# A change to a kernel

A Trainium2 kernel in raw Bass. Each change is traced through the code before it is run; then its result is given, and at the end why.

## The inputs

From the reference program:

~~~python
D_MODEL = 1024
BATCH = 1
SEQ = 512
DEPTH = 2
DEC_BATCH = 1
DEC_SEQ = 64
PAST_LEN = 512
F32 = jnp.float32
CHUNK = 64
N_EVEN = (DEPTH + 1) // 2
N_ODD = DEPTH // 2
EPS = 1e-6
A_HEADS = 4
A_DK = D_MODEL // A_HEADS
A_DV = D_MODEL // A_HEADS
A_QK = A_HEADS * A_DK
A_W = A_HEADS * A_DV
B_HEADS = 4
B_DK = D_MODEL // B_HEADS
B_DV = D_MODEL // B_HEADS
B_QK = B_HEADS * B_DK
B_W = B_HEADS * B_DV
ROPE_BASE = 10000.0
C_HEADS = 4
C_DK = D_MODEL // 2 // C_HEADS
C_DV = D_MODEL // C_HEADS
C_QK = C_HEADS * C_DK
C_W = C_HEADS * C_DV
C_RANK = 16
C_TAU = 16.0
D_DK = 128
D_DV = 128
D_HEADS = D_MODEL // D_DK
D_QK = D_HEADS * D_DK
D_W = D_HEADS * D_DV
CONV_W = 4
CONV_CH = 2 * D_QK + D_W
EVEN_IN = 2 * A_QK + 2 * A_W + 2 * B_QK + B_W + A_W + B_W + 2 * A_HEADS
ODD_IN = 2 * C_QK + C_W + C_RANK + 2 * D_QK + D_W + 2 * D_HEADS + C_W + D_W
kernel_name = 'hybrid_stream_mlstm_ret_gla_gdn'
~~~

The reference program's inputs, by name, type and shape:

~~~text
x_prompt: float32 [1, 512, 1024]
x_sample: float32 [1, 64, 1024]
c_prompt: float32 [1, 1024]
c_sample: float32 [1, 1024]
state_mlstm_C: float32 [1, 1, 4, 256, 256]
state_mlstm_n: float32 [1, 1, 4, 256]
state_mlstm_m: float32 [1, 1, 4]
state_ret: float32 [1, 1, 4, 256, 256]
state_gla: float32 [1, 1, 4, 128, 256]
state_gdn: float32 [1, 1, 8, 128, 128]
cache_gdn_conv: float32 [1, 1, 3, 3072]
w_ada: float32 [2, 1024, 3072]
b_ada: float32 [2, 3072]
g_pre: float32 [2, 1024]
g_post: float32 [2, 1024]
w_in_even: float32 [1, 1024, 9224]
b_if_even: float32 [1, 8]
g_head_even: float32 [1, 2048]
w_out_even: float32 [1, 2048, 1024]
w_in_odd: float32 [1, 1024, 7200]
w_a2: float32 [1, 16, 512]
b_a2: float32 [1, 512]
conv_w: float32 [1, 4, 3072]
a_log: float32 [1, 8]
dt_bias: float32 [1, 8]
g_head_odd: float32 [1, 2048]
w_out_odd: float32 [1, 2048, 1024]
~~~

## The kernel

This version passes the check below. Parts that the changes do not touch are left out, as marked.

~~~python
from contextlib import ExitStack
import numpy as np
import concourse.bass as bass
from concourse import mybir
F32 = mybir.dt.float32
F32R = mybir.dt.float32r
U32 = mybir.dt.uint32
ACT = mybir.ActivationFunctionType
ALU = mybir.AluOpType
AX = mybir.AxisListType
P = 128
D = 1024
KT = D // P
SEQ, DEC = 512, 64
TOK = SEQ + DEC
HALF = TOK // 2
PT = SEQ // P
T = PT + 1
EPS = 1e-6
NEG = -1e30
EVEN_H, GLA_H, GDN_H = 4, 4, 8
RANK = 16
LEVELS = (2, 8, 32)
COND = [0] * PT + [1]
# ... lines 25 to 50 left out
    where, at = {}, 0
# ... lines 52 to 57 left out
        self.sem, self.per, self.first = sem, per, first
    def done(self, turn, k):
        return self.sem, turn * self.per + (self.first + k + 1)
    def before(self, turn, k):
        return self.sem, turn * self.per + (self.first + k)
# ... lines 63 to 103 left out
        last = pe.matmul(out, a, b, start=(n == 0), stop=(n == len(pairs) - 1))
# ... lines 105 to 109 left out
def log_sigmoid(act, dve, x, a, b, out, S, turn=0):
# ... lines 111 to 117 left out
    act.activation(b, a, ACT.Exp, scale=-1.0).then_inc(S["exp"].sem, 1)
# ... lines 119 to 126 left out
        name, self.at = FIRST_TILES[phase]
# ... lines 128 to 144 left out
class Front:
    def __init__(self, nc, ph, M, IN, ada_at):
# ... lines 147 to 174 left out
        self.high, self.tmp_ready, self.low, self.pair = f("hT_high", KT), f("hT_value", 2 * KT), f("hT_low", KT), f("hT_pair", 2)
        self.wg_hi, self.wg_lo, self.gates_psum = f("w_gates_high"), f("w_gates_low"), f("gates_psum_first", 2)
# ... lines 177 to 187 left out
    def sp_ada(self, sp, b):
        c0 = (b % 2) * D + (b // 2) * 512
        for j in range(2):
            src = self.IN["w_ada"][0, j * 512:(j + 1) * 512, c0:c0 + 512].rearrange("(k p) n -> p k n", p=P)
# ... lines 192 to 197 left out
    def act(self, act, high_qk):
        M, IN, PS = self.M, self.IN, self.M["ps"]
        vec, conv = self.vec, self.conv_rows
        for src, at, n in ((IN["c_prompt"][0], 0, 8), (IN["c_sample"][0], 8, 8), (IN["g_pre"].rearrange("l n -> (l n)"), 16, 16),
                           (IN["g_head_even"][0], 32, 16), (IN["g_head_odd"][0], 48, 16), (IN["b_a2"][0], 64, 4),
                           (IN["b_ada"].rearrange("l n -> (l n)"), 68, 48)):
            act.dma_start(vec[at:at + n, :], src.rearrange("(r c) -> r c", c=P)).then_inc(self.rows_loaded.sem, 16)
        for src, at, n in ((IN["conv_w"][0].rearrange("j n -> (j n)"), 0, 96), (IN["g_post"].rearrange("l n -> (l n)"), 96, 16)):
# ... lines 206 to 215 left out
        for t in range(T):
# ... lines 217 to 223 left out
            if t == 1:
                act.wait_ge(*self.vec_copied.done(0, 1))
                act.activation(self.tc, M["vec"][:, 0:16], ACT.Tanh, scale=0.5).then_inc(self.tanh_done.sem, 1)
# ... lines 227 to 229 left out
        for g in range(2):
# ... lines 231 to 239 left out
            for k in range(4 * g, 4 * g + 4):
                for m, at in ((0, slice(0, SEQ)), (1, slice(SEQ, TOK))):
                    last = act.activation(M["hT_high"][:, k, at], self.xnT[:, k, at], ACT.Identity,
                                          bias=M["modT"][:, 0, k, m:m + 1], scale=M["modT"][:, 0, KT + k, m:m + 1])
# ... lines 244 to 247 left out
    def pool(self, pool):
# ... lines 249 to 258 left out
        pool.tensor_copy(M["hT_pair"][:, :, 0:DEC], M["hT_high"][:, :, SEQ:TOK]).then_inc(self.pair.sem, 1)
        pool.wait_ge(*self.low.done(0, KT - 1))
        pool.tensor_copy(M["hT_pair"][:, :, DEC:P], M["hT_low"][:, :, SEQ:TOK]).then_inc(self.pair.sem, 1)
    def pe(self, pe):
        M, PS = self.M, self.M["ps"]
# ... lines 264 to 298 left out
    def pe_projections(self, pe, w, qk_psum):
        M, PS = self.M, self.M["ps"]
# ... lines 301 to 303 left out
        for k in range(KT):
            pe.wait_ge(*self.low.done(0, k))
            first, last = k == 0, k == KT - 1
            for half in range(2):
# ... lines 308 to 311 left out
                if last:
                    g.then_inc(self.gates_psum.sem, 1)
                    q.then_inc(qk_psum.sem, 1)
    def dve(self, dve, low_qk):
        M, PS, vec = self.M, self.M["ps"], self.M["vec"]
# ... lines 317 to 343 left out
        for b in range(4):
# ... lines 345 to 351 left out
            scale = M["modT"][:, 0, KT + k0:KT + k0 + 4, :]
            dve.tensor_tensor(scale, self.columns(b), both(76), ALU.add).then_inc(self.scale_step.sem, 1)
            dve.wait_ge(*self.scale_step.done(0, b // 2))
            dve.tensor_tensor(scale, scale, both(16), ALU.mult).then_inc(self.mod_ready.sem, 1)
# ... lines 356 to 372 left out
class MemoryGates:
# ... lines 374 to 382 left out
        self.S = {n: s("gate_ls_" + n) for n in ("abs", "exp", "plus", "log")}
# ... lines 384 to 406 left out
    def act_take(self, act):
        act.wait_ge(*self.loaded.done(0, 47))
        for half in range(2):
            act.wait_ge(*self.front.gates_psum.done(0, half))
# ... lines 411 to 420 left out
    def act_exp(self, act):
        act.wait_ge(*self.S["abs"].done(0, 0))
        act.activation(self.b, self.a, ACT.Exp, scale=-1.0).then_inc(self.S["exp"].sem, 1)
# ... lines 424 to 461 left out
        M, H, PS = self.M, EVEN_H, self.M["ps"]
# ... lines 463 to 471 left out
    def dve_columns(self, dve):
        M, H, bank, col, bro, arg = self.M, EVEN_H, self.M["ps"][5], self.col, self.bro, self.arg
        dve.wait_ge(*self.cols_psum.done(0, 0))
        dve.wait_ge(*self.cleared.done(0, 1))
        src = bank[:, 0:3 * T * H].rearrange("p (n t h) -> p n t h", n=3, t=T)
        dve.tensor_copy(col[:, :, 0:PT, :], src[:, :, 0:PT, :]).then_inc(self.columns.sem, 1)
        dve.tensor_copy(col[0:DEC, :, PT, :], src[0:DEC, :, PT, :]).then_inc(self.columns.sem, 1)
        dve.tensor_copy(bro[:].rearrange("p n t h -> p (n t h)"), bank[:, 3 * T * H:5 * T * H]).then_inc(self.columns.sem, 1)
# ... lines 480 to 494 left out
class LaterModulation:
    def __init__(self, ph, M, IN, kind, acc, more, more_free):
        self.M, self.IN, self.kind, self.acc, self.more_free = M, IN, kind, acc, more_free
# ... lines 498 to 503 left out
    def sp_load(self, sp, h, first):
        w = self.IN["w_ada"]
        for k in range(4) if first else range(4, KT):
            at = slice(k * P, (k + 1) * P)
            if self.kind == "B":
                src = w[1, at, bass.ds(h * 512 + D, 512)]
            elif isinstance(h, int):
                c0 = 2 * D if h == 0 else 2 * D + 512
                src = w[0, at, c0:c0 + 512]
# ... lines 513 to 540 left out
    def dve_take(self, dve, h):
        M = self.M
        if self.kind == "B":
            out = M["later"][:, bass.ds(h + 4, 1)]
        elif isinstance(h, int):
# ... lines 546 to 574 left out
class DeltaGates:
# ... lines 576 to 603 left out
    def act_exp(self, act):
# ... lines 605 to 607 left out
        act.activation(self.tb[:], self.ta[:], ACT.Exp, scale=-1.0).then_inc(self.exp_ready.sem, 1)
# ... lines 609 to 635 left out
    def pe_columns(self, pe):
        M, H, bank = self.M, self.H, self.M["ps"][5]
        pe.wait_ge(self.rows_ready.sem, 1)
        for n, r in enumerate((self.grow[:, 0, :], self.gi[:, 1, :])):
            for t in range(T):
                at = (n * T + t) * H
                pe.transpose(bank[0:rows(t), at:at + H], r[:, cols(t)], M.c("ident", H, H))
        pe.matmul(bank[:, 2 * T * H:3 * T * H], M.c("ones", H), self.ge_rows[:].rearrange("p t h -> p (t h)"),
                  start=True, stop=True).then_inc(self.cols_psum.sem, 1)
    def dve_columns(self, dve):
        M, H, bank, col, bro, arg = self.M, self.H, self.M["ps"][5], self.col, self.bro, self.arg
        dve.wait_ge(self.cols_psum.sem, 1)
        dve.wait_ge(self.cleared.sem, 1)
        src = bank[:, 0:2 * T * H].rearrange("p (n t h) -> p n t h", n=2, t=T)
        dve.tensor_copy(col[:, :, 0:PT, :], src[:, :, 0:PT, :])
        dve.tensor_copy(col[0:DEC, :, PT, :], src[0:DEC, :, PT, :])
        dve.tensor_copy(bro[:].rearrange("p t h -> p (t h)"), bank[:, 2 * T * H:3 * T * H]).then_inc(self.step.sem, 1)
# ... lines 653 to 666 left out
        self.sem = nc.alloc_semaphore(f"{ph.name}_{name}")
        ph.counters.append(self)
def heads(nc, M, IN, OUT, kind):
    H, DV = 4, 256
    DT = {"A": 2, "B": 2, "C": 1}[kind]
    NV = DV + 1 if kind == "A" else DV
    NG = 2 * DV if kind == "A" else DV
# ... lines 674 to 677 left out
    q0, k0, v0 = {"A": (0, D, 2 * D), "B": (4 * D, 5 * D, 6 * D), "C": (0, 512, D)}[kind]
    gates0 = {"A": [3 * D, 7 * D], "B": [8 * D], "C": [5 * D + 32]}[kind]
    S_in = IN[{"A": "state_mlstm_C", "B": "state_ret", "C": "state_gla"}[kind]][0, 0]
    pS = OUT[{"A": "pC", "B": "pret", "C": "pgla"}[kind]][0, 0]
    sS = OUT[{"A": "sC", "B": "sret", "C": "sgla"}[kind]][0, 0]
    g_col = {"A": 32, "B": 40, "C": 48}[kind]
    g_row = {"A": 0, "B": 8, "C": 0}[kind]
    ms_scale = 1.0 / (4 * DV) if kind == "A" else 1.0 / DV
    QS = (P if kind == "C" else DV) ** -0.5
    PS = M["ps"]
    with Phase(nc, M, {"A": "mlstm", "B": "retention", "C": "gla"}[kind], first=1) as ph:
# ... lines 689 to 691 left out
        lead = 0 if kind == "B" else 1
# ... lines 693 to 698 left out
        vh, vl = (sb(n, [P, KT, NG + DV], F32R) for n in ("w_v_high", "w_v_low"))
# ... lines 700 to 703 left out
        if kind in "AB":
            acc = sb("later_sum", [P, 2, 512]) if kind == "B" else M.gT[0][:].rearrange("p a t -> p (a t)")[
                :, 14 * TOK:14 * TOK + D].rearrange("p (m c) -> p m c", m=2)
            more = sb("later_ring", [P, 2, 512]) if kind == "B" else M.gT[0][:].rearrange("p a t -> p (a t)")[
                :, 12 * TOK:12 * TOK + D].rearrange("p (m c) -> p m c", m=2)
            later = LaterModulation(ph, M, IN, kind, acc, more, front.ada_psum if kind == "A" else None)
        qk = sb("qkT", [P, CT, TOK]) if kind == "B" else M["gT"][:, 8:8 + CT, :]
        v = sb("v", [P, NV])
        th = sb("tanh", [P, NG])
        zs = sb("z_silu", [P, DV])
        sT = sb("scores", [P, P])
        kw = sb("k_weighted", [P, DT * P])
        num_a, num, g = sb("intra", [P, NV]), sb("num", [P, NV]), sb("g", [P, DV])
        hg = sb("h_gated", [P, DV]) if kind == "A" else None
        gs = sb("sample_gates", [DEC, NG])
        sq = sb("squares", [P, DV])
        sm = sb("small", [P, 8])
        St = [sb("state_prompt", [P, DT, NV]), sb("state_sample", [P, DT, NV])] if kind == "C" else [x[:, :, 0:NV] for x in M["states"]]
        if kind == "A":
            E, arg = sb("E", [P, P]), sb("E_arg", [P, P])
            logit_ready, decay_ready = sig("logit_ready", T), sig("decay_ready", T)
        if kind in "BC":
            raw = sb("qkT_raw", [P, CT, TOK]) if kind == "B" else M["gT"][:, 12:12 + CT, :]
        if kind == "B":
            ra, rb = M["negM"][:, 0, :], M["negM"][:, 1, :]
        if kind == "C":
            wa = sb("w_a2", [RANK, P])
            la, lb, lc, bT = (sb(n, [P, TOK]) for n in ("ls_x", "ls_a", "ls_b", "cum_a"))
            ends = sb("block_ends", [P, 3, T])
            eend = sb("block_exps", [P, 3, T])
            Sc = sb("state_scaled", [P, DV])
            nS = sb("state_new", [P, DV])
            wal = sig("w_a2_loaded", 16)
            Lg = {n: sig("ls_" + n) for n in ("abs", "exp", "plus", "log")}
            shifted, exps, b_ready = sig("b_shifted"), sig("b_exps", 3), sig("b_ready")
            sc_ready, nS_ready = sig("state_scaled_ready", PT), led("state_new_ready", T)
        first = FirstLoads(ph, M, IN, {"A": "retention", "B": "output0", "C": "gdn"}[kind])
        NC = (NG + DV) // P
        after = {"A": (0, 2, 2, 4, 4, 6), "B": (0, 2, 4, 6), "C": (1, 2, 3, 4)}[kind]
        wql = [sig(f"w_qk_loaded{i}", 16 * CT // 2) for i in range(2)]
        wvl = [sig(f"w_v_loaded{i}", 16 * NC // 2) for i in range(2)]
        qk_high, qk_low, v_high, v_low = sig("w_qk_split_high", CT), sig("w_qk_split_low", CT), sig("w_v_split_high", NC), led("w_v_split_low", NC)
        sl = sig("state_loaded", 32 if kind == "A" else 16)
        p_st, s_st = led("prompt_state_stored", 32 if kind == "A" else 16), led("sample_state_stored", 32 if kind == "A" else 16)
        qk_psum, qk_copied, qk_ready = sig("qk_psum", NP, lead=NP), led("qk_copied", NP), sig("qk_ready")
        filled = sig("filled")
        gates_psum, tanh_done, scores_psum, scores_ready, nums_psum, squared, mean_ready, rstd_ready = (sig(n, T) for n in (
            "gates_psum", "tanh_done", "scores_psum", "scores_ready", "nums_psum", "squared", "mean_ready", "rstd_ready"))
        (gates_used, v_psum, v_copied, kw_ready, intra_copied, state_psum, state_ready, g_ready, gT_psum, gT_copied) = (
            led(n, T) for n in ("gates_used", "v_psum", "v_copied", "kw_ready", "intra_copied", "state_psum", "state_ready",
                                "g_ready", "gT_psum", "gT_copied"))
        num_ready = led("num_ready", PT)
        v_half, gates_half, gates_summed = sig("sample_v_half"), sig("sample_gates_half"), sig("sample_gates_summed")
        if kind == "A":
            den, hg_ready = sig("den_step", 4 * T), led("h_gated_ready", T)
        NL = {"A": 0, "B": 11, "C": 5}[kind]
# ... lines 760 to 765 stand in the diff
            else:
                eng.wait_ge(*qk_psum.done(h - 1, NA + 2 * (CT - 2 + ct) + 1))
        def high_qk(act, h, ct):
            if h is None:
                return
            act.wait_ge(*wql[ct % 2].done(h, 16 * (ct // 2) + 15))
            qk_slot_free(act, h, ct)
            act.activation(qkh[:, ct % 2], rqk[:, ct % 2], ACT.Copy).then_inc(qk_high.sem, 1)
        def low_qk(dve, h, ct):
            if h is None:
                return
            dve.wait_ge(*qk_high.done(h, ct))
            qk_slot_free(dve, h, ct)
            dve.tensor_tensor(qkl[:, ct % 2], rqk[:, ct % 2], qkh[:, ct % 2].bitcast(F32), ALU.subtract).then_inc(qk_low.sem, 1)
        def high_v(act, h, c):
            if c < 2:
                act.wait_ge(*v_psum.before(h, 0))
            act.wait_ge(*wvl[c % 2].done(h, 16 * (c // 2) + 15))
            act.activation(vh[:, :, c * P:(c + 1) * P], rv[:, c % 2], ACT.Copy).then_inc(v_high.sem, 1)
        def low_v(dve, h, c):
            if c < 2:
                dve.wait_ge(*v_psum.before(h, 0))
            dve.wait_ge(*v_high.done(h, c))
            dve.tensor_tensor(vl[:, :, c * P:(c + 1) * P], rv[:, c % 2], vh[:, :, c * P:(c + 1) * P].bitcast(F32), ALU.subtract
                              ).then_inc(v_low.sem, 1)
        with nc.Block() as block:
            @block.sync
            def _(sp):
                def load_qk(h, ct):
                    c0 = q0 + ct * P if ct < DT else k0 + (ct - DT) * P
                    sp.dma_start(rqk[:, ct % 2], w_in[:, :, bass.ds(h * (DT * P) + c0, P)]).then_inc(wql[ct % 2].sem, 16)
                def load_v(h, c):
                    c0 = (gates0 + [v0])[c // 2] + c % 2 * P
                    sp.wait_ge(*(v_low.done(h, c - 2) if c >= 2 else v_low.before(h, 0)))
                    sp.dma_start(rv[:, c % 2], w_in[:, :, bass.ds(h * DV + c0, P)]).then_inc(wvl[c % 2].sem, 16)
                def turn(h, ahead):
                    early = 2 if kind != "A" and isinstance(h, int) and h == 0 else 0
                    if kind == "C":
# ... lines 804 to 820 left out
                    if kind != "A" and isinstance(h, int) and h == 0:
                        store_gates(M, sp, 0 if kind == "B" else 1)
# ... lines 823 to 849 left out
                if kind == "B":
# ... lines 851 to 855 left out
                if kind == "B":
# ... lines 857 to 869 left out
                        pool.tensor_scalar(sm[0:R, 4:5], sm[0:R, 3:4], ms_scale, EPS, ALU.mult, ALU.add).then_inc(mean_ready.sem, 1)
                        pool.wait_ge(*mean_ready.done(h, t))
                        pool.tensor_tensor(sm[0:R, 5:6], sm[0:R, 4:5], M.c("half", R), ALU.pow).then_inc(rstd_ready.sem, 1)
                if kind == "A":
                    ph.clear_done(front.first_signals)
            @block.tensor
            def _(pe):
                def turn_g(h, t):
                    pe.wait_ge(*g_ready.done(h, t))
                    pe.wait_ge(*gT_copied.before(h, t))
                    pe.sem_inc(M.passed, 1)
                    R = rows(t)
                    for d in range(2):
                        last = pe.transpose(PS[7][:, d * P:d * P + R], g[0:R, d * P:(d + 1) * P], M.c("ident", R, R))
                    if later and t == PT - 1:
                        later.pe_total(pe, h)
                    last.then_inc(gT_psum.sem, 1)
                def turn(h, previous):
                    pe.wait_ge(*(nS_ready if kind == "C" else state_ready).before(h, 0))
                    if kind == "C":
                        pe.wait_ge(*wal.done(h, 15))
                        for n in range(2):
                            pe.wait_ge(*qk_copied.before(h, 0))
                            pe.matmul(PS[n][:, 0:HALF], wa[:], M["a1T"][0:RANK, n * HALF:(n + 1) * HALF],
                                      start=True, stop=True).then_inc(qk_psum.sem, 1)
                        if previous is not None:
                            turn_g(previous, T - 1)
                    for ct in range(CT):
                        pe.wait_ge(*qk_low.done(h, ct))
                        if kind == "A" and previous is None and ct == 0:
                            front.pe_projections(pe, (qkh[:, 0], qkl[:, 0]), qk_psum)
                            continue
                        for half in range(2):
                            n = NA + 2 * ct + half
                            pe.wait_ge(*(qk_copied.done(h, n - 2) if n >= 2 else qk_copied.before(h, 0)))
                            to = slice(half * HALF, (half + 1) * HALF)
                            for k in range(KT):
                                last = split_matmul(pe, PS[half][:, 0:HALF], (qkh[:, ct % 2, k, :], qkl[:, ct % 2, k, :]),
                                                    (M["hT_high"][:, k, to], M["hT_low"][:, k, to]), k == 0, k == KT - 1)
# ... lines 909 to 922 stand in the diff
                        return last
                    def project_gates(t):
                        pe.wait_ge(*gates_used.before(h, t))
# ... lines 926 to 932 stand in the diff
                            pe.wait_ge(*v_low.done(h, NG // P - 1))
                        if t == 0:
                            project_gates(t)
                            pe.wait_ge(*v_low.done(h, NC - 1))
                            project_v(t)
# ... lines 938 to 951 stand in the diff
                            pe.wait_ge(*(sl.done(h, sl.per - 1) if t == PT else state_ready.before(h, t)))
                            matmul_chain(pe, PS[5][0:R, 0:NV], [(qk[:, d, cs], St[t // PT][:, d, :]) for d in range(DT)])
                        pe.wait_ge(*scores_ready.done(h, t))
                        pe.wait_ge(*v_copied.done(h, t))
                        pe.wait_ge(*intra_copied.before(h, t))
                        pairs = [(sT[0:R, 0:R], v[0:R, :])]
                        if t and kind == "C":
                            pe.wait_ge(*sc_ready.done(h, t - 1))
                            pairs.append((qk[:, 0, cs], Sc[:]))
                        pe.sem_inc(M.passed, 1)
                        matmul_chain(pe, PS[6][0:R, 0:NV], pairs).then_inc(nums_psum.sem, 1)
                        pe.wait_ge(*kw_ready.done(h, t))
                        pe.wait_ge(*(nS_ready if kind == "C" else state_ready).before(h, t))
                        pe.sem_inc(M.passed, 1)
                        for d in range(DT):
                            last = pe.matmul(PS[d][:, 0:NV], kw[0:R, d * P:(d + 1) * P], v[0:R, :], start=True, stop=True)
                        last.then_inc(state_psum.sem, 1)
                        if t:
                            turn_g(h, t - 1)
                if kind == "A":
                    front.pe(pe)
                turn(0, None)
                if kind == "C":
                    turn(1, 0)
                    chain.pe_columns(pe)
                with pe.Fori(2 if kind == "C" else 1, H) as h:
                    turn(h, h - 1)
                turn_g(H - 1, T - 1)
            @block.scalar
            def _(act):
                def turn(h, ahead, gates=False):
                    for n in range(NP):
                        ct, half = (n - NA) // 2, n % 2
                        act.wait_ge(*qk_psum.done(h, n))
                        to = slice(half * HALF, (half + 1) * HALF)
                        if n < NA:
                            act.sem_inc(M.passed, 1)
                            act.activation(la[:, to], PS[half][:, 0:HALF], ACT.Identity, bias=M["vec"][:, bass.ds(h + 64, 1)]
                                           ).then_inc(qk_copied.sem, 1)
                            if n == NA - 1:
                                log_sigmoid(act, None, None, lb[:], lc[:], None, Lg, h)
                        else:
                            scale = QS if (ct >= DT) == (kind == "A") else 1.0
                            act.activation((qk if kind == "A" else raw)[:, ct, to], PS[half][:, 0:HALF], ACT.Copy,
                                           scale=scale).then_inc(qk_copied.sem, 1)
                        if kind == "C" and n == NA + 1:
                            act.wait_ge(*shifted.done(h, 0))
                            act.activation(lb[:], la[:], ACT.Exp).then_inc(exps.sem, 1)
                            act.activation(lc[:], la[:], ACT.Exp, scale=-1.0).then_inc(exps.sem, 1)
                            act.activation(eend[:], ends[:], ACT.Exp).then_inc(exps.sem, 1)
                        if half == 1 and 2 <= ct + 2 < CT:
                            high_qk(act, h, ct + 2)
                        for c in range(NC):
                            if after[c] == n:
                                high_v(act, h, c)
                        if kind == "A" and gates and 1 <= n <= 3:
                            (chain.act_take, chain.act_exp, chain.act_log)[n - 1](act)
                        if n == NP - 2:
                            act.wait_ge(*s_st.before(h, 0))
                            if kind == "B":
                                act.wait_ge(M.states_stored, 64)
                            src = S_in[bass.ds(h, 1)].rearrange("a (d p) v -> p (a d) v", p=P)
                            act.dma_start(St[1][:, :, 0:DV], src).then_inc(sl.sem, 16)
                            if kind == "A":
                                n_in = IN["state_mlstm_n"][0, 0][bass.ds(h, 1)].rearrange("a (d p b) -> p (a d) b", p=P, b=1)
                                act.dma_start(St[1][:, :, DV:NV], n_in, allow_slow_non_contiguous=True).then_inc(sl.sem, 16)
                    if kind == "A" and gates:
                        chain.act_columns(act)
                    for t in range(T):
                        R = rows(t)
                        if kind == "A":
# ... lines 1023 to 1041 stand in the diff
                        act.wait_ge(*nums_psum.done(h, t))
                        act.wait_ge(*g_ready.before(h, t))
                        act.activation(num_a[0:R, :], PS[6][0:R, 0:NV], ACT.Copy).then_inc(intra_copied.sem, 1)
                        if kind == "A":
                            act.wait_ge(*hg_ready.done(h, t))
                        elif kind == "B" and t:
                            act.wait_ge(*num_ready.done(h, t - 1))
                        else:
                            act.wait_ge(*intra_copied.done(h, t))
                        src = hg if kind == "A" else (num if kind == "B" and t else num_a)
                        act.activation(sq[0:R, :], src[0:R, 0:DV], ACT.Square, accum_out=sm[0:R, 3:4]).then_inc(squared.sem, 1)
                        if t in (1, 2):
                            high_qk(act, ahead, t - 1)
                            if ahead is None and kind in "AC":
                                qk_slot_free(act, H, t - 1)
                                first.act_split(act, qkh, t - 1)
                        if kind == "C" and gates and t < 3:
                            (chain.act_take, chain.act_exp, chain.act_log)[t](act)
                        if t >= PT - 1:
                            i = t - PT + 1
                            act.wait_ge(*state_ready.done(h, t))
                            st = M.states_stored if kind == "A" and ahead is None else (p_st, s_st)[i].sem
                            act.dma_start((pS, sS)[i][bass.ds(h, 1)].rearrange("a (d p) v -> p (a d) v", p=P),
                                           St[i][:, :, 0:DV]).then_inc(st, 16)
                            if kind == "A":
                                n_out = OUT[("pn", "sn")[i]][0, 0][bass.ds(h, 1)].rearrange("a (d p b) -> p (a d) b", p=P, b=1)
                                act.dma_start(n_out, St[i][:, :, DV:NV], allow_slow_non_contiguous=True).then_inc(st, 16)
                if kind == "A":
                    front.act(act, lambda ct: high_qk(act, 0, ct))
                elif kind == "B":
                    act.sem_inc(qk_high.sem, 2)
                else:
                    for ct in range(2):
                        high_qk(act, 0, ct)
                if lead:
                    turn(0, 1, True)
                if kind == "C":
                    turn(1, 2)
                    chain.act_args(act)
# ... lines 1081 to 1084 left out
            def _(dve):
                if kind == "A":
                    dve.memset(v[:, DV:NV], 1.0).then_inc(filled.sem, 1)
# ... lines 1088 to 1090 left out
                def turn(h, ahead, gates=False):
# ... lines 1092 to 1111 left out
                    elif kind == "B":
# ... lines 1113 to 1134 left out
                    elif kind == "C":
# ... lines 1136 to 1147 left out
                            dve.tensor_copy(ends[:, 0, t:t + 1], bT[:, mid:mid + 1])
                            dve.tensor_copy(ends[:, 2, t:t + 1], bT[:, end:end + 1])
                            last = dve.tensor_scalar(ends[:, 1, t:t + 1], bT[:, end:end + 1], bT[:, mid:mid + 1], None, ALU.subtract)
                        link(last)
                        for t in range(T):
                            last = dve.tensor_scalar(la[:, cols(t)], bT[:, cols(t)], ends[:, 0, t:t + 1], None, ALU.subtract)
                        last.then_inc(shifted.sem, 1)
                        dve.wait_ge(*exps.done(h, 2))
                        dve.wait_ge(*qk_copied.done(h, NA + 1))
                        link(dve.tensor_tensor(qk[:, 0, :], raw[:, 0, :], lb[:], ALU.mult))
                        for c in range(2, NC):
                            low_v(dve, h, c)
                        dve.wait_ge(*qk_copied.done(h, NP - 1))
                        dve.tensor_tensor(qk[:, 1, :], raw[:, 1, :], lc[:], ALU.mult).then_inc(qk_ready.sem, 1)
                    for t in range(T):
                        R, cs = rows(t), cols(t)
                        S = St[t // PT]
                        u = h + t * H
                        if kind == "A":
                            dve.scalar_tensor_tensor(arg[0:R, 0:R], M["negM"][0:R, bass.ds(h, 1), cs].rearrange("p a t -> p (a t)"),
                                                     M["ucol"][0:R, t, bass.ds(h, 1)], M.c("neg_causal", R)[:, 0:R],
                                                     ALU.add, ALU.add).then_inc(logit_ready.sem, 1)
                            dve.wait_ge(*decay_ready.done(h, t))
                        dve.wait_ge(*scores_psum.done(h, t))
                        if kind == "C":
                            dve.sem_inc(M.passed, 1)
                            dve.copy_predicated(sT[0:R, 0:R], M.c("mask", R)[:, 0:R].bitcast(U32), PS[4][0:R, 0:R]).then_inc(scores_ready.sem, 1)
                            dve.tensor_copy(kw[0:R, :], PS[4][0:R, P:2 * P]).then_inc(kw_ready.sem, 1)
                        else:
                            if kind == "A":
                                by, kc = E[0:R, 0:R], M["mcols"][0:R, 1, t, bass.ds(h, 1)]
                            else:
                                by = M["const"][0:R, bass.ds(h * P + M.at["decay"][0], R)]
                                kc = M["const"][0:R, bass.ds(h + M.at["k_decay"][0] + H * (t // PT), 1)]
                            dve.tensor_tensor(sT[0:R, 0:R], PS[4][0:R, 0:R], by, ALU.mult).then_inc(scores_ready.sem, 1)
                            dve.tensor_scalar(kw[0:R, :], PS[4][0:R, P:(1 + DT) * P], kc, None, ALU.mult).then_inc(kw_ready.sem, 1)
                        if kind == "C" and t == PT:
                            dve.wait_ge(*sl.done(h, sl.per - 1))
                            dve.wait_ge(*state_ready.before(h, t))
# ... lines 1187 to 1195 stand in the diff
                            if kind == "B":
                                dve.wait_ge(M.states_stored, 64)
                        if t:
                            dve.wait_ge(*state_ready.before(h, t))
                        if kind == "C" and 0 < t < PT:
                            dve.tensor_scalar(Sc[:], S[:, 0, :], eend[:, 0, t:t + 1], None, ALU.mult).then_inc(sc_ready.sem, 1)
                        if later and t and t < PT:
# ... lines 1203 to 1209 stand in the diff
                            later_step(h)
                        dve.wait_ge(*state_psum.done(h, t))
                        if kind == "C":
                            dve.tensor_scalar(nS[:], PS[0][:, 0:NV], eend[:, 1, t:t + 1], None, ALU.mult).then_inc(nS_ready.sem, 1)
                            dve.wait_ge(*nS_ready.done(h, t))
                            if t == 0:
                                dve.tensor_copy(S[:, 0, :], nS[:]).then_inc(state_ready.sem, 1)
                            else:
                                dve.scalar_tensor_tensor(S[:, 0, :], S[:, 0, :], eend[:, 2, t:t + 1], nS[:], ALU.mult, ALU.add
                                                         ).then_inc(state_ready.sem, 1)
                        else:
                            dec = (M["mcols"][:, 2, t, bass.ds(h, 1)] if kind == "A" else
                                   M["const"][:, bass.ds(h + M.at["s_decay"][0] + H * (t // PT), 1)])
                            for d in range(DT):
                                if t == 0:
                                    last = dve.tensor_copy(S[:, d, :], PS[d][:, 0:NV])
                                else:
                                    last = dve.scalar_tensor_tensor(S[:, d, :], S[:, d, :], dec, PS[d][:, 0:NV], ALU.mult, ALU.add)
                            last.then_inc(state_ready.sem, 1)
                        dve.wait_ge(*intra_copied.done(h, t))
                        n_src = num_a
                        if t and kind != "C":
                            w = (M["mcols"][0:R, 0, t, bass.ds(h, 1)] if kind == "A" else
                                 M["const"][0:R, bass.ds(h + M.at["q_decay"][0], 1)])
                            dve.scalar_tensor_tensor(num[0:R, :], PS[5][0:R, 0:NV], w, num_a[0:R, :], ALU.mult, ALU.add
                                                     ).then_inc(num_ready.sem, 1)
                            dve.wait_ge(*num_ready.done(h, t - 1))
                            n_src = num
                        if kind == "A":
                            dcol = n_src[0:R, DV:NV]
                            dve.scalar_tensor_tensor(sm[0:R, 0:1], dcol, -1.0, dcol, ALU.mult, ALU.max).then_inc(den.sem, 1)
                            dve.wait_ge(*den.done(h, 4 * t))
                            dve.tensor_tensor(sm[0:R, 1:2], sm[0:R, 0:1], M["mcols"][0:R, 3, t, bass.ds(h, 1)], ALU.max).then_inc(den.sem, 1)
                            dve.wait_ge(*den.done(h, 4 * t + 1))
                            dve.reciprocal(sm[0:R, 2:3], sm[0:R, 1:2]).then_inc(den.sem, 1)
                            dve.wait_ge(*den.done(h, 4 * t + 2))
                            dve.tensor_scalar(hg[0:R, :], n_src[0:R, 0:DV], sm[0:R, 2:3], None, ALU.mult).then_inc(den.sem, 1)
                            dve.wait_ge(*den.done(h, 4 * t + 3))
                            dve.scalar_tensor_tensor(hg[0:R, :], th[0:R, 0:DV], 1.0, hg[0:R, :], ALU.add, ALU.mult).then_inc(hg_ready.sem, 1)
# ... lines 1249 to 1252 left out
                        dve.wait_ge(*gates_used.done(h, t))
                        dve.wait_ge(*gT_psum.before(h, t))
                        dve.scalar_tensor_tensor(g[0:R, :], fin[0:R, 0:DV], sm[0:R, 5:6], zs[0:R, :], ALU.mult, ALU.mult
# ... lines 1256 to 1272 left out
                        if kind == "B" and t == PT - 1:
# ... lines 1274 to 1281 left out
                elif kind == "B":
# ... lines 1283 to 1294 left out
def gdn_heads(nc, M, IN, OUT):
# ... lines 1296 to 1300 left out
    PS = M["ps"]
# ... lines 1302 to 1308 left out
    with Phase(nc, M, "gdn", first=1) as ph:
# ... lines 1310 to 1349 left out
        led.update(proj_psum=8, gT_copied=T)
# ... lines 1351 to 1356 left out
        def bank(n, t):
# ... lines 1358 to 1371 left out
        def project(pe, h, a, b):
            for i in range(a, b) if h is not None else ():
                n, k = divmod(i, KT)
                ct, half = divmod(n, 2)
                if k == 0:
                    if half == 0:
                        pe.wait_ge(*s["w_split_low"].done(h, ct))
                    pe.wait_ge(*(s["proj_copied"].done(h, n - 2) if n >= 2 else s["proj_copied"].before(h, 0)))
                to = slice(half * HALF, (half + 1) * HALF)
                last = split_matmul(pe, PS[half][:, 0:HALF], (wh[:, ct % 2, k, :], wl[:, ct % 2, k, :]),
                                    (M["hT_high"][:, k, to], M["hT_low"][:, k, to]), k == 0, k == KT - 1)
                if k == KT - 1:
                    last.then_inc(s["proj_psum"].sem, 1)
# ... lines 1385 to 1401 left out
        def take_projection(act, h, n):
# ... lines 1403 to 1413 left out
            elif half == 0:
# ... lines 1415 to 1418 left out
        def tanh_conv(act, h, ct):
# ... lines 1420 to 1424 left out
            act.activation(thc[:, ct, :], cv[:, ct, :], ACT.Tanh, scale=0.5).then_inc(s["tanh_conv"].sem, 1)
        def tanh_z(act, h):
# ... lines 1427 to 1429 left out
            act.activation(tz, zr, ACT.Tanh, scale=0.5).then_inc(s["tanh_z"].sem, 1)
# ... lines 1431 to 1455 left out
        def save_cache(dve, h):
            if h is None:
                return
            for ct in range(3):
                for i, c0 in enumerate((SEQ, W - 3)):
                    last = dve.tensor_copy(new_cache_of(newc, i, h, ct), pj[:, ct, c0:c0 + 3])
# ... lines 1462 to 1469 left out
        def pe_turn(pe, h, ahead, previous):
# ... lines 1471 to 1482 left out
            project(pe, ahead, 0, 5)
# ... lines 1484 to 1495 left out
            project(pe, ahead, 5, 24)
# ... lines 1497 to 1506 left out
            project(pe, ahead, 24, 28)
            pe.wait_ge(*s["kq_copied"].done(h, 0))
            for i, x in enumerate((kT, qT)):
                for t in range(T):
                    last = pe.matmul(bank((2 + i, i * DEC), t), kT[:, cols(t)], x[:, cols(t)], start=True, stop=True)
            last.then_inc(s["kk_psum"].sem, 1)
            project(pe, ahead, 28, 36)
            pe.wait_ge(*s["XT1_ready"].done(h, 0))
            pe.sem_inc(M.passed, 1)
            for t in range(T):
                last = pe.transpose(bank((4, 0), t), tiles(XT, t), M.c("ident", rows(t), rows(t)))
            last.then_inc(s["X1_psum"].sem, 1)
            project(pe, ahead, 36, 38)
            pe.wait_ge(*s["X1_copied"].done(h, 0))
            for n in range(NL):
# ... lines 1522 to 1530 left out
                project(pe, ahead, fill[0], fill[1])
# ... lines 1532 to 1538 left out
                project(pe, ahead, fill[1], fill[2])
# ... lines 1540 to 1544 left out
                project(pe, ahead, fill[2], fill[3])
# ... lines 1546 to 1550 left out
                project(pe, ahead, fill[3], fill[4])
                if inner:
# ... lines 1553 to 1557 left out
                    project(pe, ahead, fill[4], fill[5])
# ... lines 1559 to 1568 left out
            for t in range(T):
# ... lines 1570 to 1582 left out
                project(pe, ahead, *END_FILL[t][0:2])
# ... lines 1584 to 1595 left out
                project(pe, ahead, *END_FILL[t][1:3])
        def act_turn(act, h, ahead, second):
# ... lines 1598 to 1626 left out
            for n in range(NL):
# ... lines 1628 to 1639 left out
                if n == 0:
# ... lines 1641 to 1643 left out
                    for t in range(T):
                        R = rows(t)
                        last = act.activation(kg[0:R, t, :], tk[0:R, t, 1, :], ACT.Copy, scale=sc[0:R, 3, t:t + 1])
                    last.then_inc(s["kg_scaled"].sem, 1)
                elif n == 1:
                    tanh_conv(act, ahead, 0)
                    take_projection(act, ahead, 5)
                    for t in range(T):
                        R = rows(t)
                        last = act.activation(bv[0:R, t, :], tk[0:R, t, 2, :], ACT.Copy, scale=M["gcols"][0:R, 2, t, bass.ds(h, 1)])
# ... lines 1654 to 1664 left out
            act.activation(wN[:, 0:SEQ], PS[2][:, :], ACT.Copy, scale=-1.0)
            act.activation(wN[:, SEQ:TOK], PS[5][:, 0:DEC], ACT.Copy, scale=-1.0).then_inc(s["w_copied"].sem, 1)
            for t in range(T):
# ... lines 1668 to 1674 left out
                elif t >= 2:
# ... lines 1676 to 1690 left out
        def dve_turn(dve, h, ahead, second):
# ... lines 1692 to 1749 left out
            for n in range(NL):
# ... lines 1751 to 1753 left out
                elif n == 2:
# ... lines 1755 to 1773 left out
            for t in range(T):
# ... lines 1775 to 1797 left out
                elif t == 1:
                    low(dve, second, 0)
                elif t == 2:
# ... lines 1801 to 1826 left out
        with nc.Block() as block:
# ... lines 1828 to 1859 left out
            def _(pe):
                project(pe, 0, 0, 8 * KT)
# ... lines 1862 to 1905 left out
def output(nc, M, IN, OUT, l):
    K, NQ = 16, D // QUARTER
# ... lines 1908 to 1912 left out
    PS = M["ps"]
# ... lines 1914 to 1919 left out
    with Phase(nc, M, f"output{l}") as ph:
        sb, sig = ph.sb, ph.counter
        gT, gh, gl, hT = M.gT[l], M.g_high[l], M.g_low[l], M.hT[1]
        pair = sb("sample_pair", [P, K, P], F32R)
# ... lines 1924 to 1944 left out
        if NORM:
# ... lines 1946 to 1956 left out
            gates_psum, gates_copied = sig("gates_psum", 2), sig("gates_copied", 6)
# ... lines 1958 to 1961 left out
        with nc.Block() as block:
            @block.sync
            def _(sp):
# ... lines 1965 to 2001 left out
                if NORM:
                    w_in = IN["w_in_odd"][0].rearrange("(k p) n -> p k n", p=P)
                    sp.wait_ge(*wg_cleared.done(0, 0))
                    for at, c0, n in ((RANKS, 2 * D, RANK), (ALPHA, 5 * D + RANK, H), (BETA, 5 * D + RANK + H, H)):
                        sp.dma_start(wg[:, :, at:at + n], w_in[:, :, c0:c0 + n]).then_inc(wg_loaded.sem, 16)
# ... lines 2007 to 2033 left out
            def _(pe):
# ... lines 2035 to 2047 left out
                def multiply(q, pos):
# ... lines 2049 to 2052 left out
                    for k in range(K):
# ... lines 2054 to 2058 left out
                        if t == PT:
                            both, out = pair[:, k, :], PS[i % 4][:, 0:QUARTER]
# ... lines 2061 to 2068 left out
                def project_gates(half):
# ... lines 2070 to 2073 left out
                    last.then_inc(gates_psum.sem, 1)
# ... lines 2075 to 2091 left out
            def _(act):
# ... lines 2093 to 2100 left out
                def high_g(pos):
                    t = ORDER[pos]
                    for k in (0, 8) if pos else (0,):
                        n = 8 if pos else K
                        out = gh[:, k:k + n, cols(t)] if pos else pair[:, :, 0:DEC]
# ... lines 2106 to 2127 left out
                def evict(pos):
# ... lines 2129 to 2133 left out
                    for k in range(4):
                        last = act.activation(ht[:, pos % 2, k, 0:R], PS[4 + 2 * (pos % 2)][:, k * P:k * P + R], ACT.Identity,
                                              bias=M["modT"][:, 1, k, COND[t]:COND[t] + 1],
                                              scale=M["modT"][:, 1, KT + k, COND[t]:COND[t] + 1])
# ... lines 2138 to 2166 left out
                if NORM:
# ... lines 2168 to 2171 left out
                    for half_ in range(2):
                        to = slice(half_ * HALF, (half_ + 1) * HALF)
                        act.wait_ge(*gates_psum.done(0, half_))
                        act.activation(M["a1T"][0:RANK, to], PS[half_][RANKS:RANKS + RANK, 0:HALF], ACT.Copy).then_inc(gates_copied.sem, 1)
                        act.activation(M["gi"][:, 0, to], PS[half_][ALPHA:ALPHA + H, 0:HALF], ACT.Identity, bias=ndt[:], scale=-1.0
# ... lines 2177 to 2179 left out
            def _(dve):
# ... lines 2181 to 2186 left out
                def low_g(pos):
                    t = ORDER[pos]
                    for k in (0, 8) if pos else (0,):
                        n = 8 if pos else K
                        dve.wait_ge(*g_hi.done(0, g_group(pos, k)))
                        hi = gh[:, k:k + n, cols(t)] if pos else pair[:, :, 0:DEC]
                        lo = gl[:, k:k + n, cols(t)] if pos else pair[:, :, DEC:P]
# ... lines 2194 to 2285 left out
def build(nc, IN, OUT, at):
    with ExitStack() as ctx:
# ... lines 2288 to 2290 left out
        M.at = at
# ... lines 2292 to 2308 left out
        M["ps"] = [ctx.enter_context(nc.psum_tensor(f"bank{i}", [P, 512], F32)) for i in range(8)]
# ... lines 2310 to 2321 left out
        with ExitStack() as layer:
# ... lines 2323 to 2327 left out
            heads(nc, M, IN, OUT, "B")
# ... lines 2329 to 2353 left out
    const, at = shape_constants()
# ... lines 2355 to 2364 left out
~~~

## The check

Each version is built for the chip and then run in the instruction-level simulator with its race detector on. The run must end, and the outputs must be finite and agree with the reference within bounds. A version can fail by a data race, a semaphore race, a deadlock, NaN or inf, wrong values, a read of memory that it has not written, or a refusal by the build. The simulator fills memory that was never written with NaN and refuses most reads of bytes that still belong to an earlier tile.

## Change 1, to the kernel above

~~~diff
--- before.py
+++ after.py
@@ -760,6 +760,10 @@
         lk = sig("vector_step", NL)
         def q_side(t):
             return slice(0, DT), cols(t)
+        def gates_bank(t):
+            return PS[2 + t % 2 if kind == "B" else 2][:, 0:NG]
+        def v_bank(t):
+            return PS[2 + t % 2][:, NG:NG + DV] if kind == "B" else PS[3][:, 0:DV]
         def qk_slot_free(eng, h, ct):
             if ct >= 2:
                 eng.wait_ge(*qk_psum.done(h, NA + 2 * (ct - 2) + 1))
@@ -909,14 +913,14 @@
                             last.then_inc(qk_psum.sem, 1)
                         if kind != "C" and ct == 0 and previous is not None:
                             turn_g(previous, T - 1)
-                    def project(t, c0, n, bank):
+                    def project(t, c0, n, bank, at=0):
                         if t == PT:
                             for k in range(KT):
                                 pair = M["hT_pair"][:, k, :]
-                                pe.matmul(PS[bank][:, 0:n], pair, vl[:, k, c0:c0 + n], start=(k == 0), stop=False)
-                                last = pe.matmul(PS[bank][:, 0:n], pair, vh[:, k, c0:c0 + n], start=False, stop=(k == KT - 1))
+                                pe.matmul(PS[bank][:, at:at + n], pair, vl[:, k, c0:c0 + n], start=(k == 0), stop=False)
+                                last = pe.matmul(PS[bank][:, at:at + n], pair, vh[:, k, c0:c0 + n], start=False, stop=(k == KT - 1))
                             return last
-                        out = PS[bank][:, 0:n]
+                        out = PS[bank][:, at:at + n]
                         for k in range(KT):
                             last = split_matmul(pe, out, (M["hT_high"][:, k, cols(t)], M["hT_low"][:, k, cols(t)]),
                                                 (vh[:, k, c0:c0 + n], vl[:, k, c0:c0 + n]), k == 0, k == KT - 1)
@@ -926,7 +930,14 @@
                         project(t, 0, NG, 2).then_inc(gates_psum.sem, 1)
                     def project_v(t):
                         pe.wait_ge(*v_copied.before(h, t))
-                        project(t, NG, DV, 3).then_inc(v_psum.sem, 1)
+                        if kind == "B":
+                            project(t, NG, DV, 2, NG).then_inc(v_psum.sem, 1)
+                        else:
+                            project(t, NG, DV, 3).then_inc(v_psum.sem, 1)
+                    def project_both(t):
+                        pe.wait_ge(*gates_used.before(h, t - 1))
+                        pe.wait_ge(*v_copied.before(h, t - 1))
+                        project(t, 0, NG + DV, 2 + t % 2).then_inc(v_psum.sem, 1)
                     for t in range(T):
                         R, cs = rows(t), cols(t)
                         if t == 0:
@@ -938,14 +949,17 @@
                             if kind == "A" and previous is None:
                                 chain.pe_columns(pe)
                             pe.wait_ge(*(qk_copied.done(h, NP - 1) if kind == "A" else qk_ready.done(h, 0)))
-                        else:
+                        elif kind != "B":
                             project_v(t)
                         pe.wait_ge(*kw_ready.before(h, t))
                         matmul_chain(pe, PS[4][0:R, 0:R], [(qk[:, DT + d, cs], qk[:, d, cs]) for d in range(DT)])
                         for d in range(DT):
                             last = pe.transpose(PS[4][0:R, (d + 1) * P:(d + 2) * P], qk[:, DT + d, cs], M.c("ident", P, P))
                         last.then_inc(scores_psum.sem, 1)
-                        if t:
+                        if kind == "B":
+                            if t + 1 < T:
+                                project_both(t + 1)
+                        elif t:
                             project_gates(t)
                         if t and kind != "C":
                             pe.wait_ge(*num_ready.before(h, t - 1))
@@ -1023,19 +1037,19 @@
                             act.wait_ge(*logit_ready.done(h, t))
                             act.activation(E[0:R, 0:R], arg[0:R, 0:R], ACT.Exp).then_inc(decay_ready.sem, 1)
                         def tanh_gates():
-                            act.wait_ge(*gates_psum.done(h, t))
+                            act.wait_ge(*(v_psum if kind == "B" else gates_psum).done(h, t))
                             act.wait_ge(*(hg_ready if kind == "A" else gates_used).before(h, t))
                             if t == PT:
                                 act.wait_ge(*gates_used.before(h, t))
-                                act.activation(gs[:], PS[2][DEC:P, 0:NG], ACT.Copy).then_inc(gates_half.sem, 1)
+                                act.activation(gs[:], gates_bank(t)[DEC:P, :], ACT.Copy).then_inc(gates_half.sem, 1)
                                 act.wait_ge(*gates_summed.done(h, 0))
-                            act.activation(th[0:R, :], gs[:] if t == PT else PS[2][0:R, 0:NG], ACT.Tanh, scale=0.5
+                            act.activation(th[0:R, :], gs[:] if t == PT else gates_bank(t)[0:R, :], ACT.Tanh, scale=0.5
                                            ).then_inc(tanh_done.sem, 1)
                         if t == 0:
                             tanh_gates()
                         act.wait_ge(*v_psum.done(h, t))
                         act.wait_ge(*state_psum.before(h, t))
-                        act.activation(v[0:R, 0:DV], PS[3][P - R if t == PT else 0:P, 0:DV], ACT.Copy
+                        act.activation(v[0:R, 0:DV], v_bank(t)[P - R if t == PT else 0:P, :], ACT.Copy
                                        ).then_inc(v_half.sem if t == PT else v_copied.sem, 1)
                         if t:
                             tanh_gates()
@@ -1187,9 +1201,9 @@
                             dve.tensor_scalar(Sc[:], S[:, 0, :], eend[:, 0, t:t + 1], None, ALU.mult).then_inc(sc_ready.sem, 1)
                         if t == PT:
                             dve.wait_ge(*v_half.done(h, 0))
-                            dve.tensor_tensor(v[0:R, 0:DV], v[0:R, 0:DV], PS[3][0:R, 0:DV], ALU.add).then_inc(v_copied.sem, 1)
+                            dve.tensor_tensor(v[0:R, 0:DV], v[0:R, 0:DV], v_bank(t)[0:R, :], ALU.add).then_inc(v_copied.sem, 1)
                             dve.wait_ge(*gates_half.done(h, 0))
-                            dve.tensor_tensor(gs[:], gs[:], PS[2][0:R, 0:NG], ALU.add).then_inc(gates_summed.sem, 1)
+                            dve.tensor_tensor(gs[:], gs[:], gates_bank(t)[0:R, :], ALU.add).then_inc(gates_summed.sem, 1)
                             dve.wait_ge(*sl.done(h, sl.per - 1))
                         if t == 0:
                             dve.wait_ge(*p_st.before(h, 0))
@@ -1203,7 +1217,7 @@
                             later_step(h)
                         dve.wait_ge(*tanh_done.done(h, t))
                         dve.wait_ge(*g_ready.before(h, t))
-                        gate_in = gs[:, NG - DV:NG] if t == PT else PS[2][0:R, NG - DV:NG]
+                        gate_in = gs[:, NG - DV:NG] if t == PT else gates_bank(t)[0:R, NG - DV:NG]
                         dve.scalar_tensor_tensor(zs[0:R, :], th[0:R, NG - DV:NG], 1.0, gate_in, ALU.add, ALU.mult
                                                  ).then_inc(gates_used.sem, 1)
                         if later and t == 0:
~~~

### Trace

1. Hunks in order.
   - H1 adds `gates_bank(t)` and `v_bank(t)`. For B they give PS[2 + t%2] columns 0:256 and 256:512. For A and C they give PS[2] and PS[3] as before.
   - H2 adds a column start `at` to `project`.
   - H3 puts B's `project_v` at bank 2, column 256, and adds `project_both(t)`: 512 columns in bank 2 + t%2, one increment of `v_psum`.
   - H4: for B, the per-tile v and gates projections become `project_both(t + 1)`, issued after the scores of t.
   - H5: B's tanh waits on `v_psum`, and the ACT reads use the helpers.
   - H6 and H7 do the same for the DVE reads at t == PT and for `gate_in`.

2. Shapes. For B, `NG` = 256 and `DV` = 256, so `project(t, 0, NG + DV, ...)` moves 512 fp32 columns into [:, 0:512]. That is 2048 bytes, exactly one bank and exactly the moving limit of 512. `vh` and `vl` are [P, KT, NG + DV], so slice 0:512 is in bounds. For t = 4 the stationary operand is `hT_pair`, giving 128 output partitions: 0:64 from the high part, 64:128 from the low part. `v_bank(4)[P - R:P]` with R = 64 reads 64:128, and DVE adds 0:64, the same halves as before. Columns 0:256 hold gates and 256:512 hold v, in the weight order loaded by `(gates0 + [v0])[c // 2]`.

3. Tile 0. `project_gates(0)` writes bank 2 columns 0:256, then `project_v(0)` writes 256:512 with its own start. Could the second start destroy the gates? The Trainium skill's PSUM page says a first matmul clears the written bits of the bank, not its data, and that a group is harmed only if it still has accumulating matmuls to come. The gates group has finished, so its numbers stay. Could ACT read gates while PE writes v in that bank? `act.wait_ge(*(v_psum if kind == "B" else gates_psum).done(h, t))` holds tanh until the v group is done.

4. Weights present for tiles 1 to 4. Before `project_v(0)`, PE executes `pe.wait_ge(*v_low.done(h, NC - 1))`, with NC = 4, so all four chunks are split. Later calls on the same queue need no repeat. Reuse by the next head: `high_v` waits `v_psum.before(h, 0)` for c < 2, which is 5h increments. Per head these come from `project_v(0)` and `project_both(1..4)`, five in all. The fifth follows both gates and v of tile 4, so nothing still reads the old weights.

5. Bank reuse. `project_both(t)` waits `gates_used.before(h, t - 1)`, which equals done of tile t-2.
   - t = 1: count 5h, all of the preceding head; bank 3 was last used by its tile 3.
   - t = 2: count 5h + 1, so tile 0 has finished with the gates columns of bank 2.
   - t = 4: count 5h + 3, so tile 2 has finished with bank 2.

   `gates_used` comes from the DVE op reading `gate_in`, after `tanh_done`, so ACT's tanh read is covered too. `v_copied.before(h, t - 1)` covers the v columns.
   For tile 0 of the next head, `gates_used.before(h, 0)` includes tile 4. Its DVE op follows both half additions on the same in-order queue, and ACT's half reads precede them through `v_half` and `gates_half`. No PE write meets an open read.

6. Is one tile of lookahead too little or too much for the waits? At turn t, PE waits for `gates_used` of t-1 before issuing the state and nums matmuls of t.
   - For t = 1, DVE needs `tanh_done(0)`, `scores_psum(0)` and `g_ready.before(h, 0)`. The last needs the preceding head's g, whose own inputs are already issued.
   - For t = 2, DVE's tile 1 needs `g_ready` of tile 0, built from nums of tile 0, issued in turn 0.
   - For t = 3, it needs g of tile 1, whose `gT_psum.before` needs the transpose of tile 0, issued at the end of turn 1.
   - At t = 4 nothing is projected.

   The removed `project_gates(t)` waited on the same `gates_used` of t-1 at turn t; the new call for t + 1 names precisely that count. ACT's wait on `state_psum.before(h, t)` holds tile t's copy and what follows it on ACT's queue, not an earlier tile's copy. No cycle shows.

7. `gates_psum` now rises once per head in B instead of five times. The only printed B wait on it was the tanh one, replaced in H5. `v_psum` keeps five. Whether an omitted line waits on it is not visible.

8. Two readers in one bank. At t = 0, ACT runs tanh first and then copies v from bank 2 columns 256:512, all partitions. DVE, after `tanh_done.done(h, 0)` and its score products, reads bank 2 columns 0:256. Is the v copy ordered before that? No printed DVE wait before `gate_in` names `v_copied`. Formerly the banks differed. The Trainium skill's PSUM page says ACT and DVE reads of one bank and quadrant in the same cycle collide on the chip. Both are reads of disjoint columns, so no byte is contested.
   In time, ACT's copy becomes ready right after tanh, while DVE must also wait for PE's score matmuls and two transposes issued after `project_v(0)`, then run two products of its own. The overlap is unlikely, yet no semaphore forbids it.

9. At t = 1..3 the v copy precedes tanh on ACT's FIFO, so `tanh_done` closes the same question. At t = 4, ACT reading gates at 64:128 may overlap DVE reading v at 0:64 in bank 2. Those are different quadrants, which that page measures as clean.

10. A and C: the helpers return PS[2][:, 0:NG] and PS[3][:, 0:DV], `at` defaults to 0, and the `elif` branches keep the old order. Any use of banks 2 and 3 by the later-modulation code in B would lie in omitted lines.

11. Weighing. Values, counts, bank reuse and progress all close. The riskiest access is the tile 0 pair of reads in bank 2. PE writes are closed by the `gates_used.before(h, t - 1)` and `v_copied.before(h, t - 1)` waits, while the read pair rests on timing and on the reads being disjoint and harmless to values. The forecast is a pass, with a bank conflict as the chief alternative.

Verdict before the run: it passes the check (chance of passing: 74 in 100).

### Result

The version failed with a data race.

~~~text
PsumBankConflict: PSUM bank conflict (core 0): DVE READ(bank2) and the earlier Activation READ(bank2) both use PSUM bank 2, partitions 0-31, and nothing orders them: the earlier instruction is Activation instruction #269 and engine DVE is only synchronized with Activation instructions through #268.
Prior Instruction I-4970 : ACT Activation wait:S[retention_state_psum]>=R[Activation_tmp_4900] out=[dt.float32@retention_v_set:[[256, 128], [1, 256]]] in=[dt.float32@bank2_set+256:[[512, 128], [1, 256]], 0, 1, 0] func=ActivationFunctionType.Copy  update:S[retention_v_copied]++1
Current Instruction I-5306 : DVE TensorScalarPtr wait:S[retention_g_ready]>=R[DVE_tmp_5166] out=[dt.float32@retention_z_silu_set:[[256, 128], [1, 256]]] in=[dt.float32@retention_tanh_set:[[256, 128], [1, 256]], 1, dt.float32@bank2_set:[[512, 128], [1, 256]]] op0=AluOpType.add reverse0=False op1=AluOpType.mult reverse1=False apply_transpose=False is_tensor_scalar_addr=False is_scalar_tensor_tensor=True is_tensor_tensor_scan=False negate_second_output=False  update:S[retention_gates_used]++1
~~~

## Trying a fix

Step 8 found this: Activation #269 is tile 0's v copy from bank2+256, following the tanh, #268; DVE's I-5306 is the `gate_in` read of bank2, ordered only through #268. For B, the copy can precede the tanh, as in step 9's tiles.

~~~diff
--- before.py
+++ after.py
@@ -1046,5 +1046,5 @@
                             act.activation(th[0:R, :], gs[:] if t == PT else gates_bank(t)[0:R, :], ACT.Tanh, scale=0.5
                                            ).then_inc(tanh_done.sem, 1)
-                        if t == 0:
+                        if t == 0 and kind != "B":
                             tanh_gates()
                         act.wait_ge(*v_psum.done(h, t))
@@ -1052,5 +1052,5 @@
                         act.activation(v[0:R, 0:DV], v_bank(t)[P - R if t == PT else 0:P, :], ACT.Copy
                                        ).then_inc(v_half.sem if t == PT else v_copied.sem, 1)
-                        if t:
+                        if t or kind == "B":
                             tanh_gates()
                         act.wait_ge(*nums_psum.done(h, t))
~~~

With the copy first on the ACT queue, `tanh_done.done(h, 0)` also orders it before DVE's `gate_in` read. No count changes. The new order delays the tanh behind `state_psum.before(h, 0)`, whose increments PE has issued in the preceding head, so no cycle arises. A and C keep their order. The remaining risk is a use of banks 2 or 3, or of `gates_psum`, in left-out lines that the first fault hid. Chance of passing: 86 in 100.

The patched version passed the check.

The run confirms the order for tile 0 and found no second fault in B's new bank layout; the patched version was not run on a chip. The patch cures the fault without a new wait. It gives up the tile 0 tanh's freedom to run before the v copy and its `state_psum` wait. The packed bank stays. The printed lines show no other place to mend: tiles 1 to 3 already copied first, and tile 4's halves lie in different quadrants.

## Why change 1 failed

The deciding rule is from the Trainium skill's PSUM page: ACT and DVE reads of one bank and quadrant collide even on disjoint columns, and colliding readers mostly get wrong data. A chip is harmed whenever the two overlap in time; how often that happens here was not measured. Before the change v sat in bank 3 and the gates in bank 2, so these two reads needed no order.

The trace in hindsight. Step 8 saw that "no semaphore forbids it", then set the pair aside with "Both are reads of disjoint columns, so no byte is contested" and "The overlap is unlikely". Step 11 repeated this as "disjoint and harmless to values".

The first argument contradicts the page that step 8 cited, which has disjoint columns of one bank and quadrant collide, read against read. The second puts timing in the place of an order, while the race detector reports a PSUM bank conflict when nothing orders the two accesses. The printed t = 0 branch, with `tanh_gates()` ahead of the copy, together with DVE's `tanh_done` wait and no wait that implies the copy, was enough to forecast a failure in kind B.

Recounted, the deciding parts of steps 2, 5 and 9 hold: 512 columns fill one bank, `gates_used.before(h, t - 1)` gives 5h, 5h + 1 and 5h + 3 for t = 1, 2 and 4, each on top of the counter's constant `first`, and the later tiles' reads are ordered or lie in different quadrants.

To carry over. When a change packs two results that different engines read into one PSUM bank, require that semaphores order each engine's accesses of a bank and quadrant against every other engine's: TensorE's writes and the reads and writes of ACT and DVE, reads of disjoint columns included. Check separately any first trip where the engine issues its reads in another order.
